# A change to a kernel

A Trainium2 kernel in Tile. Each change is traced through the code before it is run; then its result is given, and at the end why.

## The inputs

From the reference program:

~~~python
D_MODEL = 1024
BATCH = 1
SEQ = 512
DEPTH = 2
N_HEADS = 16
HEAD_DIM = D_MODEL // N_HEADS
N_KV_HEADS = 4
GROUP = N_HEADS // N_KV_HEADS
ROT_DIM = HEAD_DIM // 4
ROPE_THETA = 500000.0
WINDOW = 128
BLOCK = 128
CONV_WIDTH = D_MODEL
CONV_K = 3
D_FF = -(-8 * D_MODEL // (3 * 256)) * 256
Q_W = N_HEADS * HEAD_DIM
KV_W = N_KV_HEADS * HEAD_DIM
IN_COLS = Q_W + 2 * KV_W + 3 * CONV_WIDTH + 2 * D_MODEL
RMS_EPS = 1e-6
NEG_INF = -1e30
kernel_name = "hybrid_gated_swa_shortconv_encoder"
_drawn_inputs = setup_inputs
def setup_inputs(seed: int = 0) -> dict:
    key = jax.random.key(seed)
    ks = jax.random.split(key, 16)
    f32 = jnp.float32
    def nrm(k, shape, fan_in):
        return jax.random.normal(k, shape, f32) * (fan_in ** -0.5)
    def gain(k):
        return 1.0 + 0.05 * jax.random.normal(k, (DEPTH, D_MODEL), f32)
    return {
        "x": jax.random.normal(ks[0], (BATCH, SEQ, D_MODEL), f32),
        "g_pre_mix": gain(ks[1]),
        "w_in": nrm(ks[2], (DEPTH, D_MODEL, IN_COLS), D_MODEL),
        "attn_sink": 0.5 * jax.random.normal(ks[3], (DEPTH, N_HEADS), f32),
        "conv_w": nrm(ks[4], (DEPTH, CONV_K, CONV_WIDTH), CONV_K),
        "w_attn_proj": nrm(ks[5], (DEPTH, Q_W, D_MODEL), Q_W),
        "w_conv_proj": nrm(ks[6], (DEPTH, CONV_WIDTH, D_MODEL), CONV_WIDTH),
        "w_out": nrm(ks[7], (DEPTH, D_MODEL, D_MODEL), D_MODEL),
        "g_post_mix": gain(ks[8]),
        "g_pre_ffn": gain(ks[9]),
        "w_gate": nrm(ks[10], (DEPTH, D_MODEL, D_FF), D_MODEL),
        "w_up": nrm(ks[11], (DEPTH, D_MODEL, D_FF), D_MODEL),
        "w_down": nrm(ks[12], (DEPTH, D_FF, D_MODEL), D_FF),
        "g_post_ffn": gain(ks[13]),
    }
def setup_inputs(seed=0):
    import zlib
    import numpy as np
    out = dict(_drawn_inputs(seed))
    spreads = {}
    factors = {'attn_sink': 8.0}
    for name, (base, spread) in spreads.items():
        noise = np.random.default_rng([zlib.crc32(name.encode()), seed]).standard_normal(out[name].shape)
        drawn = base * np.exp(spread * noise) if base else spread * noise
        out[name] = __import__('jax').numpy.asarray(drawn.astype(out[name].dtype))
    for name, factor in factors.items():
        out[name] = (out[name] * factor).astype(out[name].dtype)
    return out
~~~

## The kernel

This version passes the check below. Parts that the changes do not touch are left out, as marked.

~~~python
from contextlib import ExitStack
import numpy as np
import concourse.bass as bass
import concourse.tile as tile
from concourse import mybir
from concourse.masks import make_identity
from concourse._compat import with_exitstack
F32 = mybir.dt.float32
F32R = mybir.dt.float32r
BF16 = mybir.dt.bfloat16
AF = mybir.ActivationFunctionType
ALU = mybir.AluOpType
P = 128
D = 1024
T = 512
KT = D // P
NT = T // P
DEPTH = 2
HEADS = 16
HD = 64
KV = 4
GROUP = HEADS // KV
ROT = HD // 4
DFF = 2816
FT = DFF // P
EPS = 1e-6
AHEAD = 5
FAR = 8
LEAD = 12
NEG = -1e30
THETA = 500000.0
# ... lines 32 to 54 left out
SWAP = [(i + ROT // 2) % ROT if i < ROT else i for i in range(32)]
@with_exitstack
def encoder(ctx: ExitStack, tc: tile.TileContext, a, out):
    nc = tc.nc
    cp = ctx.enter_context(tc.tile_pool(name="cp", bufs=1))
    wp = ctx.enter_context(tc.tile_pool(name="wp", bufs=1))
    up = ctx.enter_context(tc.tile_pool(name="up", bufs=1))
    sp = ctx.enter_context(tc.tile_pool(name="sp", bufs=1))
    pp = ctx.enter_context(tc.tile_pool(name="pp", bufs=8, space=bass.MemoryType.PSUM))
    E = mybir.EngineType
    def in_order(*engines):
        return tc.manual_schedule(engines=set(engines))
    names = {}
    def nm(s):
        names[s] = names.get(s, -1) + 1
        return f"{s}_{names[s]}"
    def bank():
        return pp.tile([P, 512], F32, tag="bank", name=nm("bank"))
    def unit(shape, dtype=F32R):
        return up.tile(shape, dtype, tag="u4", bufs=22, name=nm("u4"))
    def t4(shape, dtype=F32):
        return sp.tile(shape, dtype, tag="t4", bufs=6, name=nm("t4"))
    def t2(shape, dtype=F32):
        return sp.tile(shape, dtype, tag="t2", bufs=6, name=nm("t2"))
    def small(n, s="sm"):
        return sp.tile([P, n], F32, tag=s, bufs=4, name=nm(s))
    ident = cp.tile([P, P], F32, name="ident")
    make_identity(nc, ident)
    half = cp.tile([P, 1], F32, name="half")
    nc.vector.memset(half, -0.5)
    tab = cp.tile([P, 2 * T + 3 * P], F32, name="tab")
    cos, sin, mask = tab[:, :T], tab[:, T : 2 * T], tab[:, 2 * T :]
    sink = cp.tile([P, DEPTH * HEADS], F32, name="sink")
    cw = cp.tile([P, DEPTH, 3, KT], F32, name="cw")
    cw_rows = sp.tile([DEPTH * 3 * KT, P], F32, tag="t2", bufs=6, name="cw_rows")
    def load_constants():
        nc.sync.dma_start(tab, a["tab"])
        nc.sync.dma_start(sink, a["attn_sink"].rearrange("l h -> (l h)").partition_broadcast(P))
        nc.sync.dma_start(cw_rows, a["conv_w"].rearrange("l j (c p) -> (l j c) p", p=P))
    def taps():
        pt = bank()
        rows = DEPTH * 3 * KT
        nc.tensor.transpose(pt[:, :rows], cw_rows, ident[:rows, :rows])
        nc.vector.tensor_copy(cw.rearrange("p l j c -> p (l j c)"), pt[:, :rows])
    xd = [tc.dram_tile([T, D], F32, name=f"xd{i}") for i in range(2 * DEPTH - 1)]
    def split_w(raw, h, lo, eng=nc.vector):
        nc.scalar.copy(h, raw)
        eng.tensor_tensor(out=lo, in0=raw, in1=h.bitcast(F32), op=ALU.subtract)
    def split_by_dma(h, lo, src):
        nc.scalar.copy(h, src)
        nc.scalar.activation(lo, src, AF.Copy, scale=-1.0)
        nc.gpsimd.dma_start(out=lo.bitcast(F32), in_=src, accum_op=ALU.add)
    def raw_tile():
        return wp.tile([P, 1024], F32, tag="raw", bufs=3, name=nm("raw"))
    def load_cols(w, c0, n, k0=0):
        raw = raw_tile()
        k = 1024 // n
        nc.sync.dma_start(
            raw.rearrange("p (k c) -> p k c", k=k),
            w[k0 * P : (k0 + k) * P, c0 : c0 + n].rearrange("(k p) c -> p k c", p=P),
        )
        return raw
    def hl_tile():
        return wp.tile([P, 2, 512], F32R, tag="hl", bufs=8, name=nm("hl"))
    def split_cols(raw, n):
        tiles = []
        for hf in range(2):
            hl = hl_tile()
            split_w(raw[:, hf * 512 : hf * 512 + 512], hl[:, 0], hl[:, 1])
            tiles.append(hl.rearrange("p a (k c) -> p a k c", c=n))
        per = 512 // n
        return lambda part, k: tiles[k // per][:, part, k % per]
    def w_cols(w, c0):
        return split_cols(load_cols(w, c0, P), P)
    def w_rows(w, k, resident):
        raw = raw_tile()
        nc.sync.dma_start(raw, w[k * P : (k + 1) * P, :])
        halves = []
        for hf in range(2):
            hl = unit([P, 2, 512]) if resident else hl_tile()
            split_w(raw[:, hf * 512 : hf * 512 + 512], hl[:, 0], hl[:, 1])
            halves.append(hl)
        return halves
    def mm3(acc, wh, wl, xh, xl, first, last, goes_on=False):
        nc.tensor.matmul(acc, wh, xl, start=first, stop=False, skip_group_check=goes_on)
        nc.tensor.matmul(acc, wl, xh, start=False, stop=False, skip_group_check=goes_on)
        nc.tensor.matmul(acc, wh, xh, start=False, stop=last, skip_group_check=goes_on)
    def gemm_steps(w, c0, xs):
        hl = w_cols(w, c0)
        acc = bank()
        for k in range(KT):
            mm3(acc, hl(0, k), hl(1, k), xs(k, 0), xs(k, 1), k == 0, k == KT - 1)
            yield
        return acc
    def run(steps):
        while True:
            try:
                next(steps)
            except StopIteration as e:
                return e.value
    def gemm(w, c0, xs):
        return run(gemm_steps(w, c0, xs))
    def gemm_half(accs, hls, xs, h):
        ts = slice(h * 256, h * 256 + 256)
        for acc, hl in zip(accs, hls):
            for k in range(KT):
                mm3(acc[:, ts], hl(0, k), hl(1, k), xs(k, 0)[:, ts], xs(k, 1)[:, ts], k == 0, k == KT - 1)
    def split_to(h, lo, src):
        nc.scalar.copy(h, src)
        nc.vector.tensor_tensor(out=lo, in0=src, in1=h.bitcast(F32), op=ALU.subtract)
    def g_tile(g):
        t = t4([P, D])
        nc.sync.dma_start(t, g.partition_broadcast(P))
        return t
    def rstd(ss):
        v = small(1, "v")
        nc.vector.tensor_scalar(v, ss, EPS, None, op0=ALU.add)
        return inv_sqrt(v)
    def inv_sqrt(v):
        r = small(1, "r")
        nc.gpsimd.tensor_tensor(out=r, in0=v, in1=half, op=ALU.pow)
        return r
    def square_sum(src, n):
        junk = t2([P, n], BF16)
        s = small(1, "ss")
        nc.scalar.activation(junk, src, AF.Square, scale=1.0 / 32.0, accum_out=s)
        return s
    def scale_rows(x, r, g):
        nc.vector.scalar_tensor_tensor(x, x, r, g, op0=ALU.mult, op1=ALU.mult)
    def pre_norm(x, g, xs):
        r = rstd(square_sum(x, D))
        nc.vector.scalar_tensor_tensor(xs, x, r, g, op0=ALU.mult, op1=ALU.mult)
    def turn(t, xs, hT):
        ts = slice(t * P, (t + 1) * P)
        for hf in range(2):
            pt = bank()
            for j in range(4):
                nc.tensor.transpose(
                    pt[:, j * P : (j + 1) * P], xs[:, (4 * hf + j) * P : (4 * hf + j + 1) * P], ident
                )
            ks = slice(4 * hf, 4 * hf + 4)
            split_to(hT[:, 0, ks, ts], hT[:, 1, ks, ts], pt.rearrange("p (k c) -> p k c", k=4))
    def post_norm(accs, x, g, f, store=None):
        cs = [slice(hf * 512, hf * 512 + 512) for hf in range(2)]
        with in_order(E.DVE):
# ... lines 200 to 207 left out
            for c in cs[::-1] if store else [slice(0, D)]:
                nc.vector.scalar_tensor_tensor(x[:, c], f[:, c], r, x[:, c], op0=ALU.mult, op1=ALU.add)
                if store:
                    store(c)
    def down(w, n, keep, act, after, turned, ahead=lambda: None):
        accs = [[bank() for _ in range(2)] for _ in range(NT)]
        def step(t, k, hf, hl, ak):
            ts = slice(t * P, (t + 1) * P)
            mm3(accs[t][hf], ak[0][:, ts], ak[1][:, ts], hl[:, 0], hl[:, 1], k == 0, k == n - 1)
        for k in range(n - keep):
            halves, ak = w_rows(w, k, False), act(k)
            for t in range(NT):
                for hf in range(2):
                    step(t, k, hf, halves[hf], ak)
        kept = [(act(k), w_rows(w, k, True)) for k in range(n - keep, n)]
        ahead()
        for t in range(NT):
            for hf in range(2):
                for i, (ak, halves) in enumerate(kept):
                    step(t, n - keep + i, hf, halves[hf], ak)
                if hf == 0 and t > 1:
                    turned(t - 2)
            after(t, accs[t])
    def h_tile():
        return up.tile([P, 2, KT, T], F32R, tag="h", bufs=1, name=nm("h"))
    def xs_of(hT):
        return lambda k, part: hT[:, part, k, :]
    TH = T // 2
    KH = KT // 2
    def row_of(op, k):
        n = KH // len(op)
        return op[k // n][:, :, k % n]
    def put_parts(op, src, split, cs=slice(0, TH)):
        n = KH // len(op)
        for i, x in enumerate(op):
            split(x[:, 0, :, cs], x[:, 1, :, cs], src[:, i * n : i * n + n])
    class Mixed:
        def __init__(self, hT):
            self.part = {
                (i, j): tuple(hT[:, part, i * KH : i * KH + KH, j * TH : j * TH + TH] for part in range(2))
                for i in range(2) for j in range(2)
            }
            whole = lambda i, j: [hT[:, :, i * KH : i * KH + KH, j * TH : j * TH + TH]]
            self.ops = {1: whole(0, 0), 2: whole(1, 0), 3: whole(1, 1), 7: whole(0, 1)}
        def op(self, p):
            return self.ops[p]
        def sums(self):
            def whole(i, j):
                h, lo = (x.bitcast(F32) for x in self.part[i, j])
                x = t4([P, KH, TH])
                nc.vector.tensor_tensor(out=x, in0=h, in1=lo, op=ALU.add)
                return x
            def put(p, x):
                if p not in self.ops:
                    self.ops[p] = [unit([P, 2, KH // 2, TH]) for _ in range(2)]
                put_parts(self.ops[p], x, split_to)
            x12 = whole(0, 1)
            x11 = whole(0, 0)
            nc.vector.tensor_tensor(out=x11, in0=x11, in1=x12, op=ALU.subtract)
            put(5, x11)
            x22 = whole(1, 1)
            nc.vector.tensor_tensor(out=x12, in0=x22, in1=x12, op=ALU.subtract)
            nc.vector.scalar_tensor_tensor(x22, x22, -1.0, x11, op0=ALU.mult, op1=ALU.subtract)
            put(6, x22)
            put(7, x12)
            x21 = whole(1, 0)
            nc.vector.scalar_tensor_tensor(x21, x22, -1.0, x21, op0=ALU.mult, op1=ALU.subtract)
            put(4, x21)
    class Rights:
        def __init__(self):
            self.h = up.tile([P, 4, 2, KH, TH], F32R, tag="h", bufs=1, name=nm("h"))
            self.ops = {p: [self.h[:, i]] for i, p in enumerate((1, 2, 3, 5))}
            self.x = {}
        def op(self, p):
            if p not in self.ops:
                self.ops[p] = [unit([P, 2, KH // 2, TH]) for _ in range(2)]
            return self.ops[p]
        def full(self, name):
            if name not in self.x:
                self.x[name] = unit([P, KH, TH], F32)
            return self.x[name]
        def turn(self, t, xs):
            cs = slice(t % 2 * P, t % 2 * P + P)
            pts = []
            for hf in range(2):
                pt = bank()
                for j in range(4):
                    nc.tensor.transpose(
                        pt[:, j * P : (j + 1) * P], xs[:, (4 * hf + j) * P : (4 * hf + j + 1) * P], ident
                    )
                pts.append(pt.rearrange("p (k c) -> p k c", k=KH))
            if t < 2:
                for p, name, pt in ((1, "11", pts[0]), (2, "21", pts[1])):
                    x = self.full(name)[:, :, cs]
                    nc.scalar.copy(x, pt)
                    self.put(p, x, cs)
                return
            x11, x22, x12 = (self.full(n)[:, :, cs] for n in ("11", "22", "12"))
            nc.vector.tensor_tensor(out=x11, in0=x11, in1=pts[0], op=ALU.subtract)
            self.put(5, x11, cs)
            nc.scalar.copy(x22, pts[1])
            nc.vector.tensor_tensor(out=x12, in0=x22, in1=pts[0], op=ALU.subtract)
        def put(self, p, src, cs):
            put_parts(self.op(p), src, split_by_dma if p in (7, 4) else split_to, cs)
        def sums(self, t):
            cs = slice(t % 2 * P, t % 2 * P + P)
            x11, x21, x22, x12 = (self.full(n)[:, :, cs] for n in ("11", "21", "22", "12"))
            self.put(3, x22, cs)
            nc.vector.scalar_tensor_tensor(x22, x22, -1.0, x11, op0=ALU.mult, op1=ALU.subtract)
            self.put(6, x22, cs)
            self.put(7, x12, cs)
            nc.vector.scalar_tensor_tensor(x21, x22, -1.0, x21, op0=ALU.mult, op1=ALU.subtract)
            self.put(4, x21, cs)
    class Pair:
        wide = False
        by_dma = ()
        def __init__(self, r, w0, c0, w1, c1):
            self.r, self.at = r, ((w0, c0), (w1, c1))
            self.raw, self.hl, self.done, self.halves = [None, None], {}, set(), 0
        def load(self, n, raw):
            self.raw[n] = raw
            w, c = self.at[n]
            nc.sync.dma_start(
                raw.rearrange("p (k c) -> p k c", k=KT), w[:, c : c + P].rearrange("(k p) c -> p k c", p=P)
            )
        def need(self, p):
            if self.raw[0] is None:
                self.load(0, raw_tile())
            if self.raw[1] is None and p not in (2, 1):
                self.load(1, unit([P, 1024], F32))
        def prep(self, p):
            if p in self.done:
                return
            if p == 3:
                self.prep(6)
            self.done.add(p)
            self.need(p)
            l11, l12 = self.raw[0][:, :512], self.raw[0][:, 512:]
            if p not in (2, 1):
                l21, l22 = self.raw[1][:, :512], self.raw[1][:, 512:]
            if p == 5:
                self.sums = [t2([P, 512]) for _ in range(2)]
            add = lambda out, x, y: nc.vector.tensor_tensor(out=out, in0=x, in1=y, op=ALU.add)
            if p == 2:
                src = l12
            elif p == 1:
                src = l11
            elif p == 4:
                src = l22
            elif p == 5:
                src = self.sums[0]
                add(src, l21, l22)
            elif p == 6:
                src = self.sums[1]
                add(src, self.sums[0], l11)
            elif p == 3:
                src = self.sums[0]
                add(src, self.sums[1], l12)
            else:
                src = self.sums[1]
                add(src, l11, l21)
            hl = hl_tile()
            if p in self.by_dma:
                split_by_dma(hl[:, 0], hl[:, 1], src)
            else:
                split_w(src, hl[:, 0], hl[:, 1])
            self.hl[p] = hl.rearrange("p a (k c) -> p a k c", c=P)
        def product(self, p):
            if p in (2, 5) and self.wide:
                acc = bank()
                if p == 2:
                    self.b = acc
                else:
                    self.c = acc
            elif p == 2:
                two = bank()
                self.a, self.b = two[:, :TH], two[:, TH:]
            elif p == 5:
                self.c = bank()[:, :TH]
            elif p == 1:
                if self.wide:
                    self.a = bank()
                self.v = t4([P, 4, TH])
                self.out0, self.out1 = (self.v[:, i : i + 2].rearrange("p a t -> p (a t)") for i in (2, 0))
            acc = self.b if p == 2 else self.c if p in (5, 3) else self.a
            hl, op, new = self.hl.pop(p), self.r.op(p), p in (2, 1, 5)
            for k in range(KH):
                x = row_of(op, k)
                if self.wide:
                    nc.tensor.matmul(
                        acc.rearrange("p (a t) -> p a t", a=2), hl[:, 0, k], x,
                        start=new and k == 0, stop=False, skip_group_check=True,
                    )
                    nc.tensor.matmul(
                        acc[:, :TH], hl[:, 1, k], x[:, 0], start=False, stop=k == KH - 1, skip_group_check=True
                    )
                else:
                    mm3(acc, hl[:, 0, k], hl[:, 1, k], x[:, 0], x[:, 1], new and k == 0, k == KH - 1, not new)
            if p == 2:
                return
            v0, v1, v2, v3 = (self.v[:, i] for i in range(4))
            if p == 1:
                self.total(v0, self.a)
                self.plus(v2, v0, self.b)
            elif p == 5:
                self.total(v1, self.c)
            elif p in (6, 3):
                if p == 6:
                    self.total(v0, self.a)
                self.halves += 1
                if self.halves == 2:
                    self.plus(v3, v0, self.c)
                    self.first()
            elif p == 7:
                if self.wide:
                    nc.vector.tensor_tensor(out=v1, in0=self.a[:, TH:], in1=v1, op=ALU.add)
                nc.vector.scalar_tensor_tensor(v1, self.a[:, :TH], -1.0, v1, op0=ALU.mult, op1=ALU.subtract)
            elif p == 4:
                if self.wide:
                    self.total(v0, self.a)
                    self.a = v0
                self.second()
        def total(self, v, acc):
            if self.wide:
                nc.scalar.copy(v, acc[:, TH:])
                nc.vector.tensor_tensor(out=v, in0=acc[:, :TH], in1=v, op=ALU.add)
            else:
                nc.scalar.copy(v, acc)
        def plus(self, out, x, acc):
            nc.vector.tensor_tensor(out=out, in0=acc[:, :TH], in1=x, op=ALU.add)
            if self.wide:
                nc.vector.tensor_tensor(out=out, in0=acc[:, TH:], in1=out, op=ALU.add)
        def first(self):
            pass
        def second(self):
            pass
    EARLY = 5
    READY = 3
    def orders(n, early):
        after = {1: 2, 6: 1, 7: 6, 4: 7, 3: 5}
        seq, at, opened = [], {}, 0
        def free(i, p):
            before = after.get(p)
            if before is None:
                return True
            if (i, before) not in at:
                return False
            return p == 1 or len(seq) - at[i, before] >= 3
        for i in range(early):
            seq += [(i, 2), (i, 1)]
            at[i, 2], at[i, 1] = len(seq) - 2, len(seq) - 1
        for i, p in ((0, 5), (1, 5)) if early < 3 else ((0, 5), (1, 5), (2, 5), (0, 3), (1, 3)):
            at[i, p] = len(seq)
            seq.append((i, p))
        opened = early
        while len(seq) < 7 * n:
            left = [i for i in range(opened) if (i, 4) not in at]
            pick = next(
                ((i, p) for i in left for p in (5, 6, 3, 7, 4) if (i, p) not in at and free(i, p) and (p != 4 or (i, 3) in at)), None
            )
            if opened < n and (len(left) < 2 or pick is None):
                for p in (2, 1):
                    at[opened, p] = len(seq)
                    seq.append((opened, p))
                opened += 1
                continue
            if pick is None:
                pick = next((i, p) for i in left for p in (5, 6, 3, 7, 4) if (i, p) not in at)
            at[pick] = len(seq)
            seq.append(pick)
        return seq
    def run_pairs(pairs, seq, before=lambda n: None):
        for n, (i, p) in enumerate(seq):
            before(n)
            for j, q in seq[n : n + 2 * AHEAD]:
                pairs[j].need(q)
            for j, q in seq[n : n + FAR]:
                if q in pairs[j].by_dma:
                    pairs[j].prep(q)
            for j, q in seq[n : n + AHEAD]:
                pairs[j].prep(q)
            pairs[i].product(p)
    hT = h_tile()
    g = t4([P, D])
    normed = [t4([P, D]) for _ in range(NT)]
    xsrc = a["x"]
    seq, gate_seq = orders(FT, EARLY), orders(KT, 2)
    for l in range(DEPTH):
        w_in = a["w_in"][l]
        xs = xs_of(hT)
        def rope(acc):
            r1, r2 = t2([P, T]), t2([P, T])
            nc.vector.stream_shuffle(r2, acc, SWAP)
            nc.vector.tensor_tensor(out=r1, in0=acc, in1=cos, op=ALU.mult)
            nc.vector.tensor_tensor(out=r2, in0=r2, in1=sin, op=ALU.mult)
            nc.vector.tensor_tensor(out=r1, in0=r1, in1=r2, op=ALU.add)
            return r1
        lo_p, hi_p = slice(0, HD), slice(HD, P)
        kk = []
        def key_tile(acc):
            kr = rope(acc)
            for own, other in ((lo_p, hi_p), (hi_p, lo_p)):
                u = unit([P, 2, T])
                nc.scalar.copy(u[own, 0], kr[own])
                nc.scalar.copy(u[other, 0], kr[own])
                for to in (own, other):
                    nc.vector.tensor_tensor(out=u[to, 1], in0=kr[own], in1=u[own, 0].bitcast(F32), op=ALU.subtract)
                kk.append(u)
        vv = [unit([P, 2, KV, 2, HD]) for _ in range(2)]
        va = [None] * NT
        def value_product(t, ks=range(KT)):
            if ks[0] == 0:
                va[t] = bank()[:, : KV * HD]
            ts = slice(t * P, (t + 1) * P)
            for k in ks:
                h = hv[k // 4]
                mm3(va[t], xs(k, 0)[:, ts], xs(k, 1)[:, ts], h(0, k % 4), h(1, k % 4), k == 0, k == KT - 1)
        def value_split(t):
            dst = vv[t // 2][:, t % 2]
            split_to(dst[:, :, 0], dst[:, :, 1], va[t].rearrange("p (g d) -> p g d", g=KV))
        def value_tile(t):
            value_product(t)
            value_split(t)
        if l == 0:
            with in_order(E.PE, E.Activation, E.DVE, E.Pool, E.SP):
                idle = bank()
                def warm(n):
                    for _ in range(n):
                        nc.tensor.transpose(idle[:, :P], ident, ident)
                warm(30)
                raws = []
                for t in range(NT):
                    nc.sync.dma_start(normed[t], a["x"][t * P : (t + 1) * P, :])
                    if t == 0:
                        nc.sync.dma_start(g, a["g_pre_mix"][0].partition_broadcast(P))
# ... lines 543 to 589 left out
        for acc in ka:
            key_tile(acc)
        qs = [None] * KT
        def query_tile(n):
            acc = yield from gemm_steps(w_in, Q0 + n * P, xs)
            qr = rope(acc)
            u = unit([P, 2, T])
            for i, (own, other) in enumerate(((lo_p, hi_p), (hi_p, lo_p))):
                nc.scalar.copy(u[own, i], qr[own])
                nc.vector.tensor_tensor(out=u[other, i], in0=qr[own], in1=u[own, i].bitcast(F32), op=ALU.subtract)
            qs[n] = u
        def blocks(b):
            return max(b - 1, 0), min(b + 1, NT - 1)
# ... lines 603 to 645 left out
        def weights(at, n):
            pt = bank()
            for i, p in enumerate(at["p"]):
                nc.tensor.transpose(pt[:, i * P : (i + 1) * P], p[:, n * P : (n + 1) * P], ident)
            hl = t4([P, 2, T], F32R)
            split_to(hl[:, 0], hl[:, 1], pt)
            at["hl"] = hl
        def values(at, n):
# ... lines 654 to 658 left out
            v = vv[kb // 2][:, kb % 2, g].rearrange("p a d -> p (a d)")
            for part in range(2):
                nc.tensor.matmul(
                    o, v, hl[:, 1 - part], start=n == 0 and part == 0, stop=kb == hi_b and part == 1
                )
            if kb < hi_b:
                return
            ov = o.rearrange("p (n i c) -> p n i c", n=2, i=2)
            tmp = t2([P, 2, P])
            r = t2([P, 2, P])
            with in_order(E.Activation, E.DVE):
                nc.scalar.copy(tmp[lo_p], ov[hi_p, :, 0])
                nc.scalar.copy(tmp[hi_p], ov[lo_p, :, 1])
                nc.vector.tensor_tensor(out=r[hi_p], in0=ov[hi_p, :, 1], in1=tmp[hi_p], op=ALU.add)
                nc.vector.tensor_tensor(out=r[lo_p], in0=ov[lo_p, :, 0], in1=tmp[lo_p], op=ALU.add)
            for n in range(2):
                u = qs[2 * g + n]
                split_to(u[:, 0, b * P : (b + 1) * P], u[:, 1, b * P : (b + 1) * P], r[:, n])
        cy = [None] * KT
        held = {}
        def conv_job(c, which):
            if which == 0:
                acc = yield from gemm_steps(w_in, CX0 + c * P, xs)
                cx = t2([P, T])
                nc.scalar.copy(cx, acc)
                held["cx"] = cx
            elif which == 1:
                acc = yield from gemm_steps(w_in, CC0 + c * P, xs)
                u = t2([P, T + 2])
                nc.gpsimd.memset(u[:, 0:1], 0.0)
                nc.gpsimd.memset(u[:, T + 1 : T + 2], 0.0)
                nc.vector.tensor_tensor(out=u[:, 1 : T + 1], in0=acc, in1=held["cx"], op=ALU.mult)
                y = t2([P, T])
                nc.scalar.activation(y, u[:, :T], AF.Copy, scale=cw[:, l, 0, c : c + 1])
                for j in (1, 2):
                    nc.vector.scalar_tensor_tensor(
                        y, u[:, j : j + T], cw[:, l, j, c : c + 1], y, op0=ALU.mult, op1=ALU.add
                    )
                held["y"] = y
            else:
                acc = yield from gemm_steps(w_in, CB0 + c * P, xs)
                y = held["y"]
                nc.vector.tensor_tensor(out=y, in0=acc, in1=y, op=ALU.mult)
                u = unit([P, 2, T])
                split_to(u[:, 0], u[:, 1], y)
                cy[c] = u
        yc = [None] * KT
        def conv_proj(m):
            acc = yield from gemm_steps(a["w_conv_proj"][l], m * P, lambda k, part: cy[k][:, part])
            if m % 2 == 0:
                held["yc"] = unit([P, 2, T], F32)
            yc[m] = held["yc"][:, m % 2]
            nc.scalar.copy(yc[m], acc)
        def products():
            for c in range(KT):
                if 2 + c < KT:
                    yield from query_tile(2 + c)
                for i in range(3):
                    yield from conv_job(c, i)
            for m in range(KT):
                yield from conv_proj(m)
        units = [{"unit": (g, b)} for g in range(KV) for b in range(NT)]
        pieces = [[lambda: scores(units[0], 0)], [lambda: (scores(units[0], 2), softmax(units[0]))], [], [], []]
        behind = None
        for i, at in enumerate(units):
            lo_b, hi_b = blocks(at["unit"][1])
            ahead = units[i + 1] if i + 1 < len(units) else None
            for n in range(hi_b - lo_b + 1):
                first, second = [], []
                if behind:
                    second.append(lambda f=behind: values(*f))
                if ahead and n == 0:
                    first.append(lambda ahead=ahead: scores(ahead, 0))
                second.append(lambda at=at, n=n: weights(at, n))
                if ahead and n == 0:
                    second.append(lambda ahead=ahead: (scores(ahead, 2), softmax(ahead)))
                pieces += [first, second]
                behind = (at, n)
        pieces += [[], [lambda: values(*behind)]]
        for n in range(2):
            run(query_tile(n))
        steps = products()
        total, done = (KT - 2 + 4 * KT) * KT, 0
        for _ in range(LEAD):
            next(steps)
        total -= LEAD
        for i, piece in enumerate(pieces):
            for f in piece:
                f()
            while done * len(pieces) < total * (i + 1):
                next(steps, None)
                done += 1
        run(steps)
        mix, ya = [None] * KT, [None] * KT
        mixed = Mixed(hT)
        class Gates(Pair):
            by_dma = (4,)
            def first(self):
                nc.scalar.activation(self.out0, self.out0, AF.Sigmoid)
                nc.vector.tensor_tensor(out=self.out0, in0=self.out0, in1=ya[self.m], op=ALU.mult)
            def second(self):
                m, out = self.m, self.out1
                nc.scalar.activation(out[:, :TH], self.a, AF.Sigmoid, scale=-1.0)
                nc.scalar.activation(out[:, TH:], out[:, TH:], AF.Sigmoid)
                nc.vector.tensor_tensor(out=out, in0=out, in1=yc[m], op=ALU.mult)
                nc.vector.tensor_tensor(out=out, in0=out, in1=self.out0, op=ALU.add)
                u = unit([P, 2, T])
                split_to(u[:, 0], u[:, 1], out)
                mix[m] = u
        gates = []
        for m in range(KT):
            gates.append(Gates(mixed, w_in, GA0 + m * P, w_in, GB0 + m * P))
            gates[m].m = m
        mixed.sums()
        for m in range(KT):
            acc = gemm(a["w_attn_proj"][l], m * P, lambda k, part: qs[k][:, part])
            if m % 2 == 0:
                held["ya"] = t4([P, 2, T]) if m < KT // 2 else unit([P, 2, T], F32)
            ya[m] = held["ya"][:, m % 2]
            nc.scalar.copy(ya[m], acc)
        run_pairs(gates, gate_seq)
        r = Rights()
        gpo, gpr = g_tile(a["g_post_mix"][l]), g_tile(a["g_pre_ffn"][l])
        src, dst = xsrc, xd[2 * l]
        normed2 = [None] * NT
        def after_mix(t, accs):
            x, f = t4([P, D]), t4([P, D])
            nc.sync.dma_start(x, src[t * P : (t + 1) * P, :])
            post_norm(accs, x, gpo, f)
            nc.sync.dma_start(dst[t * P : (t + 1) * P, :], x)
            pre_norm(x, gpr, f)
            normed2[t] = f
            if t == 1:
                for p in (2, 1):
                    pairs[READY].prep(p)
        act = [None] * FT
        class Gated(Pair):
            def first(self):
                nc.scalar.activation(self.out0, self.out0, AF.Silu)
            def second(self):
                f = self.f
                if f % 2 == 0:
                    held["act"] = unit([P, 2, T], F32)
                out = act[f] = held["act"][:, f % 2]
                nc.vector.scalar_tensor_tensor(
                    out[:, :TH], self.a, -1.0, self.out0[:, :TH], op0=ALU.mult, op1=ALU.mult
                )
                nc.gpsimd.tensor_tensor(out=out[:, TH:], in0=self.v[:, 1], in1=self.out0[:, TH:], op=ALU.mult)
        pairs = []
        for f in range(FT):
            pairs.append(Gated(r, a["w_gate"][l], f * P, a["w_up"][l], f * P))
            pairs[f].f = f
            if READY <= f < EARLY:
                pairs[f].by_dma = (2, 1)
            if f >= EARLY:
                pairs[f].by_dma, pairs[f].wide = (4, 2), True
        def ahead():
            for i in range(READY):
                pairs[i].load(0, raw_tile())
            pairs[0].load(1, unit([P, 1024], F32))
            for i in range(READY, EARLY):
                pairs[i].load(0, unit([P, 1024], F32))
            pairs[1].load(1, unit([P, 1024], F32))
            for i, p in seq[: 2 * READY]:
                pairs[i].prep(p)
        with in_order(E.Pool):
            down(
                a["w_out"][l], KT, 5, lambda k: (mix[k][:, 0], mix[k][:, 1]), after_mix,
                lambda t: r.turn(t, normed2[t]), ahead,
            )
            for p in (2, 1):
                pairs[READY + 1].prep(p)
        xsrc = dst
        def turn_rest(n):
            if n == 1:
                r.turn(2, normed2[2])
                pairs[0].prep(5)
            if n == 2 * EARLY - 2:
                r.turn(3, normed2[3])
                pairs[1].prep(5)
                r.sums(2)
                r.sums(3)
        run_pairs(pairs, seq, turn_rest)
        last = l == DEPTH - 1
        gpo = g_tile(a["g_post_ffn"][l])
        if not last:
            hT = h_tile()
            gpr = g_tile(a["g_pre_mix"][l + 1])
        src, dst = xsrc, out if last else xd[2 * l + 1]
        normed = [None] * NT
        def after_ffn(t, accs):
            x, f = t4([P, D]), t4([P, D])
            nc.sync.dma_start(x, src[t * P : (t + 1) * P, :])
            if last:
                ts = slice(t * P, (t + 1) * P)
                post_norm(accs, x, gpo, f, lambda c: (nc.scalar if c.start else nc.sync).dma_start(dst[ts, c], x[:, c]))
                return
            post_norm(accs, x, gpo, f)
            nc.sync.dma_start(dst[t * P : (t + 1) * P, :], x)
            pre_norm(x, gpr, f)
            normed[t] = f
        def turned(t):
            if not last:
                turn(t, normed[t], hT)
        def parts_of(k):
            u = unit([P, 2, T])
            split_to(u[:, 0], u[:, 1], act[k])
            return u[:, 0], u[:, 1]
        down(a["w_down"][l], FT, 6, parts_of, after_ffn, turned)
        xsrc = dst
_INS = [
    "x", "g_pre_mix", "w_in", "attn_sink", "conv_w", "w_attn_proj", "w_conv_proj", "w_out",
    "g_post_mix", "g_pre_ffn", "w_gate", "w_up", "w_down", "g_post_ffn",
]
def kernel(**inputs):
    import concourse.bacc as bacc
    from concourse.bass_utils import run_bass_kernel_spmd as run
    nc = bacc.Bacc("TRN2", target_bir_lowering=False, num_devices=1)
    arrays, aps = {}, {}
    for name in _INS:
# ... lines 879 to 882 left out
        aps[name] = nc.dram_tensor(f"in_{name}_dram", v.shape, mybir.dt.from_np(v.dtype), kind="ExternalInput").ap()
    tab = shape_constants()
    arrays["tab_dram"] = tab
    aps["tab"] = nc.dram_tensor("tab_dram", tab.shape, F32, kind="ExternalInput").ap()
    out = nc.dram_tensor("out_0_dram", (T, D), F32, kind="ExternalOutput").ap()
# ... lines 888 to 892 left out
~~~

## The check

Each version is built for the chip and then run in the instruction-level simulator with its race detector on. The run must end, and the outputs must be finite and agree with the reference within bounds. A version can fail by a data race, a semaphore race, a deadlock, NaN or inf, wrong values, a read of memory that it has not written, or a refusal by the build. The simulator fills memory that was never written with NaN and refuses most reads of bytes that still belong to an earlier tile. Tile gives a tile its slot at its first write; tiles of one tag take their slots in the order in which the code first writes them, while other ready work may be reordered; a deadlock over slots is found when the kernel is built.

## Change 1, to the kernel above

~~~diff
--- before.py
+++ after.py
@@ -96,6 +96,7 @@
         rows = DEPTH * 3 * KT
         nc.tensor.transpose(pt[:, :rows], cw_rows, ident[:rows, :rows])
         nc.vector.tensor_copy(cw.rearrange("p l j c -> p (l j c)"), pt[:, :rows])
+    ycd = [tc.dram_tile([P, KT, T], F32, name=f"ycd{i}") for i in range(DEPTH)]
     xd = [tc.dram_tile([T, D], F32, name=f"xd{i}") for i in range(2 * DEPTH - 1)]
     def split_w(raw, h, lo, eng=nc.vector):
         nc.scalar.copy(h, raw)
@@ -320,6 +321,7 @@
             self.put(4, x21, cs)
     class Pair:
         wide = False
+        tiles = 1
         by_dma = ()
         def __init__(self, r, w0, c0, w1, c1):
             self.r, self.at = r, ((w0, c0), (w1, c1))
@@ -340,6 +342,8 @@
                 return
             if p == 3:
                 self.prep(6)
+            if p == 7:
+                self.prep(3)
             self.done.add(p)
             self.need(p)
             l11, l12 = self.raw[0][:, :512], self.raw[0][:, 512:]
@@ -373,31 +377,27 @@
                 split_w(src, hl[:, 0], hl[:, 1])
             self.hl[p] = hl.rearrange("p a (k c) -> p a k c", c=P)
         def product(self, p):
-            if p in (2, 5) and self.wide:
-                acc = bank()
-                if p == 2:
-                    self.b = acc
-                else:
-                    self.c = acc
-            elif p == 2:
-                two = bank()
-                self.a, self.b = two[:, :TH], two[:, TH:]
-            elif p == 5:
-                self.c = bank()[:, :TH]
+            if p == 2:
+                self.ab = bank()
+                self.b = self.ab if self.wide else self.ab[:, TH:]
             elif p == 1:
-                if self.wide:
-                    self.a = bank()
+                self.a = bank() if self.wide else self.ab[:, :TH]
                 self.v = t4([P, 4, TH])
                 self.out0, self.out1 = (self.v[:, i : i + 2].rearrange("p a t -> p (a t)") for i in (2, 0))
+            elif p == 5:
+                self.c = bank() if self.wide else bank()[:, :TH]
             acc = self.b if p == 2 else self.c if p in (5, 3) else self.a
             hl, op, new = self.hl.pop(p), self.r.op(p), p in (2, 1, 5)
+            wide = acc.shape[-1] == T
+            if wide:
+                for k in range(KH):
+                    nc.tensor.matmul(
+                        acc.rearrange("p (a t) -> p a t", a=2), hl[:, 0, k], row_of(op, k),
+                        start=new and k == 0, stop=False, skip_group_check=True,
+                    )
             for k in range(KH):
                 x = row_of(op, k)
-                if self.wide:
-                    nc.tensor.matmul(
-                        acc.rearrange("p (a t) -> p a t", a=2), hl[:, 0, k], x,
-                        start=new and k == 0, stop=False, skip_group_check=True,
-                    )
+                if wide:
                     nc.tensor.matmul(
                         acc[:, :TH], hl[:, 1, k], x[:, 0], start=False, stop=k == KH - 1, skip_group_check=True
                     )
@@ -419,23 +419,23 @@
                     self.plus(v3, v0, self.c)
                     self.first()
             elif p == 7:
-                if self.wide:
-                    nc.vector.tensor_tensor(out=v1, in0=self.a[:, TH:], in1=v1, op=ALU.add)
-                nc.vector.scalar_tensor_tensor(v1, self.a[:, :TH], -1.0, v1, op0=ALU.mult, op1=ALU.subtract)
+                if wide:
+                    nc.vector.tensor_tensor(out=v1, in0=acc[:, TH:], in1=v1, op=ALU.add)
+                nc.vector.scalar_tensor_tensor(v1, acc[:, :TH], -1.0, v1, op0=ALU.mult, op1=ALU.subtract)
             elif p == 4:
-                if self.wide:
-                    self.total(v0, self.a)
+                if wide:
+                    self.total(v0, acc)
                     self.a = v0
                 self.second()
         def total(self, v, acc):
-            if self.wide:
+            if acc.shape[-1] == T:
                 nc.scalar.copy(v, acc[:, TH:])
                 nc.vector.tensor_tensor(out=v, in0=acc[:, :TH], in1=v, op=ALU.add)
             else:
                 nc.scalar.copy(v, acc)
         def plus(self, out, x, acc):
             nc.vector.tensor_tensor(out=out, in0=acc[:, :TH], in1=x, op=ALU.add)
-            if self.wide:
+            if acc.shape[-1] == T:
                 nc.vector.tensor_tensor(out=out, in0=acc[:, TH:], in1=out, op=ALU.add)
         def first(self):
             pass
@@ -443,7 +443,8 @@
             pass
     EARLY = 5
     READY = 3
-    def orders(n, early):
+    SOON = 2
+    def orders(n, early, lag):
         after = {1: 2, 6: 1, 7: 6, 4: 7, 3: 5}
         seq, at, opened = [], {}, 0
         def free(i, p):
@@ -452,7 +453,7 @@
                 return True
             if (i, before) not in at:
                 return False
-            return p == 1 or len(seq) - at[i, before] >= 3
+            return p == 1 or len(seq) - at[i, before] >= lag
         for i in range(early):
             seq += [(i, 2), (i, 1)]
             at[i, 2], at[i, 1] = len(seq) - 2, len(seq) - 1
@@ -465,7 +466,7 @@
             pick = next(
                 ((i, p) for i in left for p in (5, 6, 3, 7, 4) if (i, p) not in at and free(i, p) and (p != 4 or (i, 3) in at)), None
             )
-            if opened < n and (len(left) < 2 or pick is None):
+            if opened < n and (len(left) < (2 if opened == n - 1 else 2) or pick is None):
                 for p in (2, 1):
                     at[opened, p] = len(seq)
                     seq.append((opened, p))
@@ -481,17 +482,24 @@
             before(n)
             for j, q in seq[n : n + 2 * AHEAD]:
                 pairs[j].need(q)
-            for j, q in seq[n : n + FAR]:
-                if q in pairs[j].by_dma:
-                    pairs[j].prep(q)
-            for j, q in seq[n : n + AHEAD]:
-                pairs[j].prep(q)
+            for far in (True, False):
+                left = FAR if far else AHEAD
+                for j, q in seq[n : n + FAR]:
+                    left -= pairs[j].tiles
+                    if left < 0:
+                        break
+                    if not far or q in pairs[j].by_dma:
+                        pairs[j].prep(q)
             pairs[i].product(p)
     hT = h_tile()
     g = t4([P, D])
     normed = [t4([P, D]) for _ in range(NT)]
     xsrc = a["x"]
-    seq, gate_seq = orders(FT, EARLY), orders(KT, 2)
+    seq = orders(FT, EARLY, 3)
+    merge_seq = []
+    for n, item in enumerate(orders(KT, 2, 3)):
+        tiles = range(5) if n == 0 else [5 + (n - 20) // 12] if n >= 20 and (n - 20) % 12 == 0 else []
+        merge_seq += [(KT + m, 0) for m in tiles if m < KT] + [item]
     for l in range(DEPTH):
         w_in = a["w_in"][l]
         xs = xs_of(hT)
@@ -702,13 +710,11 @@
                 u = unit([P, 2, T])
                 split_to(u[:, 0], u[:, 1], y)
                 cy[c] = u
-        yc = [None] * KT
         def conv_proj(m):
             acc = yield from gemm_steps(a["w_conv_proj"][l], m * P, lambda k, part: cy[k][:, part])
-            if m % 2 == 0:
-                held["yc"] = unit([P, 2, T], F32)
-            yc[m] = held["yc"][:, m % 2]
-            nc.scalar.copy(yc[m], acc)
+            y = t2([P, T])
+            nc.scalar.copy(y, acc)
+            nc.sync.dma_start(ycd[l][:, m], y)
         def products():
             for c in range(KT):
                 if 2 + c < KT:
@@ -749,10 +755,41 @@
                 next(steps, None)
                 done += 1
         run(steps)
-        mix, ya = [None] * KT, [None] * KT
+        mix, ya, yc = [None] * KT, [None] * KT, [None] * KT
         mixed = Mixed(hT)
+        class Projected:
+            by_dma, tiles = (), 2
+            def __init__(self, m):
+                self.m, self.raw, self.hl = m, None, None
+            def need(self, p):
+                if self.raw is None:
+                    self.raw = load_cols(a["w_attn_proj"][l], self.m * P, P)
+            def prep(self, p):
+                self.need(p)
+                if self.hl is None:
+                    self.hl = split_cols(self.raw, P)
+            def product(self, p):
+                m = self.m
+                if m % 2 == 0:
+                    held["ya"] = unit([P, 2, T], F32)
+                ya[m] = held["ya"][:, m % 2]
+                acc = bank()
+                for k in range(KT):
+                    mm3(acc, self.hl(0, k), self.hl(1, k), qs[k][:, 0], qs[k][:, 1], k == 0, k == KT - 1)
+                nc.scalar.copy(ya[m], acc)
+        def parts_of(x):
+            u = unit([P, 2, T])
+            split_to(u[:, 0], u[:, 1], x)
+            return u[:, 0], u[:, 1]
         class Gates(Pair):
-            by_dma = (4,)
+            by_dma, wide = (4, 2, 1), True
+            def product(self, p):
+                super().product(p)
+                m = self.m
+                if p == 2 and m % 2 == 0:
+                    u = unit([P, 2, T], F32)
+                    nc.sync.dma_start(u, ycd[l][:, m : m + 2])
+                    yc[m], yc[m + 1] = u[:, 0], u[:, 1]
             def first(self):
                 nc.scalar.activation(self.out0, self.out0, AF.Sigmoid)
                 nc.vector.tensor_tensor(out=self.out0, in0=self.out0, in1=ya[self.m], op=ALU.mult)
@@ -761,22 +798,20 @@
                 nc.scalar.activation(out[:, :TH], self.a, AF.Sigmoid, scale=-1.0)
                 nc.scalar.activation(out[:, TH:], out[:, TH:], AF.Sigmoid)
                 nc.vector.tensor_tensor(out=out, in0=out, in1=yc[m], op=ALU.mult)
-                nc.vector.tensor_tensor(out=out, in0=out, in1=self.out0, op=ALU.add)
-                u = unit([P, 2, T])
-                split_to(u[:, 0], u[:, 1], out)
-                mix[m] = u
+                if m < SOON:
+                    nc.vector.tensor_tensor(out=out, in0=out, in1=self.out0, op=ALU.add)
+                    mix[m] = parts_of(out)
+                    return
+                if (m - SOON) % 2 == 0:
+                    held["mix"] = unit([P, 2, T], F32)
+                mix[m] = held["mix"][:, (m - SOON) % 2]
+                nc.vector.tensor_tensor(out=mix[m], in0=out, in1=self.out0, op=ALU.add)
         gates = []
         for m in range(KT):
             gates.append(Gates(mixed, w_in, GA0 + m * P, w_in, GB0 + m * P))
             gates[m].m = m
         mixed.sums()
-        for m in range(KT):
-            acc = gemm(a["w_attn_proj"][l], m * P, lambda k, part: qs[k][:, part])
-            if m % 2 == 0:
-                held["ya"] = t4([P, 2, T]) if m < KT // 2 else unit([P, 2, T], F32)
-            ya[m] = held["ya"][:, m % 2]
-            nc.scalar.copy(ya[m], acc)
-        run_pairs(gates, gate_seq)
+        run_pairs(gates + [Projected(m) for m in range(KT)], merge_seq)
         r = Rights()
         gpo, gpr = g_tile(a["g_post_mix"][l]), g_tile(a["g_pre_ffn"][l])
         src, dst = xsrc, xd[2 * l]
@@ -823,7 +858,7 @@
                 pairs[i].prep(p)
         with in_order(E.Pool):
             down(
-                a["w_out"][l], KT, 5, lambda k: (mix[k][:, 0], mix[k][:, 1]), after_mix,
+                a["w_out"][l], KT, 5, lambda k: mix[k] if k < SOON else parts_of(mix[k]), after_mix,
                 lambda t: r.turn(t, normed2[t]), ahead,
             )
             for p in (2, 1):
@@ -860,11 +895,7 @@
         def turned(t):
             if not last:
                 turn(t, normed[t], hT)
-        def parts_of(k):
-            u = unit([P, 2, T])
-            split_to(u[:, 0], u[:, 1], act[k])
-            return u[:, 0], u[:, 1]
-        down(a["w_down"][l], FT, 6, parts_of, after_ffn, turned)
+        down(a["w_down"][l], FT, 6, lambda k: parts_of(act[k]), after_ffn, turned)
         xsrc = dst
 _INS = [
     "x", "g_pre_mix", "w_in", "attn_sink", "conv_w", "w_attn_proj", "w_conv_proj", "w_out",
~~~

### Trace

1. The diff, hunk by hunk.
 - `ycd`: two new DRAM tiles [128, 8, 512].
 - `Pair`: `tiles = 1`, and `prep(7)` now calls `prep(3)` first.
 - `product`: banks for `a`, `b`, `c` chosen per pair; high matmuls all issued before low ones; width read from `acc.shape[-1]`. `total` and `plus` follow.
 - `orders` gains `lag`; `2 if opened == n - 1 else 2` is still 2.
 - `run_pairs`: look-ahead weighted by `tiles`. `merge_seq` mixes in items (8+m, 0).
 - `conv_proj`: result goes through `t2` to `ycd`, no longer to u4.
 - `Projected`, `parts_of`, wide `Gates` with `by_dma` (4,2,1), `yc` reloaded, `mix` kept as F32 pairs from m=2. The `ya` loop is removed.
 - Both `down` calls take their operands through `parts_of`.

2. `product`, narrow pairs (feed-forward f<5). p=2: `self.ab` bank, `b` = columns 256–511. p=1: `a` = columns 0–255 of that bank, with start=True. The Trainium skill's PSUM page says such a start clears the written bits of the whole bank × quadrants, not data. Is `b` accumulated afterwards? Only p=2 writes `b`, so its data stands. `c` has its own bank.

3. `product`, wide. `acc` is [128,512], so `wide` is true. The first k=0 matmul covers all 512 columns with start=True for p in (2,1,5); the later high matmuls and then the low ones into `acc[:, :TH]` accumulate. The terms are wh·xh and wh·xl in the two halves and wl·xh in the left half: the same three. For gates `row_of` gives `hT[:, :, k, 0:256]`-like views [128,2,256], matching `acc.rearrange("p (a t) -> p a t", a=2)`, 512 columns and one bank.

4. Wide results. `total` copies the right half and adds the left, so each vector op has one PSUM input, as the PSUM page requires. p=4 sets `self.a = v0`; `second` then runs Sigmoid in place on v0, while `out[:, TH:]` is v1, left by p=7 as −(sum)−v1. Algebra unchanged.

5. Gate order by hand, `orders(8,2,3)`: 0:(0,2) 1:(0,1) 2:(1,2) 3:(1,1) 4:(0,5) 5:(1,5) 6:(0,6) 7:(0,3) 8:(1,6) 9:(0,7) 10:(1,3) 11:(1,7) 12:(0,4) 13,14: gate 2 opens, 15:(1,4) 16,17: gate 3 opens, 18:(2,5) … 24:(3,3) 25:(2,4) 26,27: gate 4 … 38:(4,4) 39,40: gate 6, 41:(5,3) 42:(5,7) 43:(6,5) 44:(6,6) 45:(5,4) 46,47: gate 7 … 55:(7,4). In `merge_seq`, P0–P4 take positions 0–4, P5 position 25, P6 38, P7 51.

6. Is `ya[m]` set before `first` reads it? Gate 0's `first` falls at (0,3), position 12; P0 is position 0. Gate 5: (5,3), position 48, after P5 at 25. Gate 6: (6,3), index 48, position 56, after P6. Gate 7: index 53, after P7 at 51. Every read has its writer earlier.

7. `yc`: p=2 of an even gate loads `ycd[l][:, m : m + 2]`; the odd gate's `second` comes later. All eight `conv_proj` stores precede it in code through `run(steps)`, and Tile orders the DRAM tile's write and read, as it must for `xd`.

8. Does `prep(7)` overwrite `sums[1]` before 3 reads it? The new call forbids it. `prep(3)` needs `sums` from 5, which precedes 6 and 3 in every gate (20 before 23 and 24 for gate 3). At most two gates hold sums: 4 of 6 `t2`.

9. `hl`, 8 slots. The far window stops at weight 8, counted from the current item, so prepared but unconsumed tiles never exceed 8. At step 0: P0 and P1 prepared (4 tiles), P2 would make `left` negative. For feed-forward pairs `tiles` is 1, which gives the old windows of 8 and 5.

10. `raw`, 3 slots, first-write order P0–P4, G0, G1, G2, G3, P5, G4, P6, G5, G6, P7, G7. At step 0 `need` asks for seven loads. P3's load waits for P0's split, which depends on no later load. A gate holds its raw until `prep(7)`: G0 position 14, G1 16, G2 28, G3 34, G4 42, G5 49. G3 (position 21) takes G0's slot, P5 (25) takes G1's, P7 takes G4's. No cycle.

11. u4, 22 slots: the tightest place. qs (8) live to P7; operands 5, 6, 4 of `Mixed` (6) live to the end. Eight remain.
 - Position 20: ya23, ya45, raw1 of gates 2 and 3, mix0, yc23, mix1: 7.
 - Position 34: ya45, mix0, mix1, yc23, raw1 of gate 4, mix23, yc45, raw1 of gate 5: 8.
 - Position 38: yc23 has died at 37, ya67 arrives: 8.
 - Position 41: raw1 of gate 4 has died, raw1 of gate 6 arrives: 8.
 - Position 45, (4,4): `held["mix"] = unit(...)` for gates 4 and 5 is a ninth; at 46 yc67 is a tenth.

12. Is that a deadlock? mix45 needs one release. raw1 of gate 5 is last read by `prep(4)` of gate 5, coded at step 47 (window 47–50, P7, 52, 53 = 8). That prep needs an `hl` slot, hence earlier products, and ScalarE plus the accumulating DMA. Product (6,2) at 46 reads `hl`, hT and a bank, none of which waits on mix45. So the prep is ready work that may overtake the waiting vector add. yc67 then needs ya45, freed by `first` of gate 5 after (5,3) at 48; (6,1) needs a `t4` for v6 (v4, v5, v6 of 6 slots), and neither it nor (5,3) needs yc67. raw1 of gate 7 (step 49) waits for P7's release of qs or for gate 5's `second`; P7 needs raw, `hl` and a bank, all loaded from earlier requests. yc67's first reader is gate 6's `second`, later still. The waits form a chain, not a loop; the cost is a stall.

13. Banks. Two open wide gates hold at most a and c each, plus one b and one `Projected` acc: 6 of 8. The initial pair gives a, b, a, b at most, and each b is read out at its p=1.

14. `down` for w_out: k=0,1 tuples, k=2 `parts_of(mix[2])`, kept k=3–7 with 5 part units and 10 halves = 15, plus 4 from `ahead` = 19, the same 19 as with mix units. Each F32 mix pair dies as its second `parts_of` runs, before `ahead`. `in_order(E.Pool)` gains no Pool instruction from `parts_of`, which uses ScalarE and VectorE.

15. `split_by_dma` for gate p=2 and 1: `lo` = −rounded, then the Pool DMA adds the raw source. Accumulation is legal only from GpSimd by the DMA page, and it is issued there; its read of raw holds the raw slot until it lands.

16. Left-out parts of `values`, `scores` and `softmax` come earlier and are not altered. Weighing: no bad read or bank overlap was found. The riskiest point is u4 at position 45, asking for 23 of 22; it closes because `self.prep`'s reads of gate 5's raw1 and the ya45 readers do not depend on mix45. The riskiest new access, the `ycd` reload, is closed by the tracked `nc.sync.dma_start(ycd[l][:, m], y)`. The forecast is a pass, with deadlock as the remaining doubt.

Verdict before the run: it passes the check (chance of passing: 78 in 100).

### Result

The version passed the check. It also gave the right result on a Trainium2 chip.

## Why change 1 passed

A near version deadlocked:

~~~text
DeadlockException: Deadlock detected!
Tile raw_47_3290 (needed by I-3291, InstDMACopy from kernel.py::113) is waiting for a slot of tag 'raw' of pool 'wp' (bufs=3); all of that tag's slots are held by raw_44_3284, raw_45_3286, raw_46_3288.
If the tiles on a line above must be live at the same time, raise bufs= for their tag or give some of them another tag.
  line 919, in kernel: with tile.TileContext(nc) as tc:
~~~

From that version to this one (the hunks that bear on the fault; 6 others are left out):

~~~diff
--- before.py
+++ after.py
@@ -322,4 +322,5 @@
     class Pair:
         wide = False
+        tiles = 1
         by_dma = ()
         def __init__(self, r, w0, c0, w1, c1):
@@ -486,9 +483,12 @@
             for j, q in seq[n : n + 2 * AHEAD]:
                 pairs[j].need(q)
-            for j, q in seq[n : n + FAR]:
-                if q in pairs[j].by_dma:
-                    pairs[j].prep(q)
-            for j, q in seq[n : n + AHEAD]:
-                pairs[j].prep(q)
+            for far in (True, False):
+                left = FAR if far else AHEAD
+                for j, q in seq[n : n + FAR]:
+                    left -= pairs[j].tiles
+                    if left < 0:
+                        break
+                    if not far or q in pairs[j].by_dma:
+                        pairs[j].prep(q)
             pairs[i].product(p)
     hT = h_tile()
@@ -759,5 +759,5 @@
         mixed = Mixed(hT)
         class Projected:
-            by_dma = ()
+            by_dma, tiles = (), 2
             def __init__(self, m):
                 self.m, self.raw, self.hl = m, None, None
~~~

The easiest break was the first trip of `run_pairs` over `merge_seq`. `need` asks for `raw` tiles in the order P0–P4, gate 0, gate 1, on three slots, so gate 0's load waits for P2's split to release its raw.

The rule is the task's: tiles of one tag are first written in code order. The near version's far loop ran first, over `seq[n : n + FAR]`: P0–P4, (0,2), (0,1), (1,2). The near version's `by_dma` line for `Gates` is not printed (the passing version has `(4, 2, 1)`); with any set that holds 2 this loop prepared at least (0,2) and (1,2), so their `hl` tiles came before P0's. Gate 0's split needs its raw, queued behind P3 and P4. P3's raw needs P0's split, whose `hl` must follow gate 0's. That is a cycle. The message shows `raw_47` waiting on `raw_44`–`raw_46`, likely P3 behind P0–P2; the exact numbering depends on left-out loads.

`by_dma, tiles = (), 2` with `left -= pairs[j].tiles` breaks it. At step 0 the far count runs 6, 4, 2, 0, −2 and stops at P4; the near count prepares P0 and P1. Step 1 prepares P2. Only step 2 reaches (0,2), whose raw can take P2's slot.

The trace in hindsight. The forecast was right. Steps 9 and 10 decided it: the two-tile weight stops the window before any gate, and "P3's load waits for P0's split, which depends on no later load" is true. Neither step saw that `hl` first-write order is what makes this matter, so the key risk was closed only partly.

Step 10 is false in "until `prep(7)`: G0 position 14, G1 16, G2 28, G3 34, G4 42, G5 49". Those are the positions of product 7; with the window `prep(7)` is coded at steps 10, 12, 25, 30, 39 and 45. The conclusion survives.

Step 9's "never exceed 8" holds for the gates only. Before the feed-forward `run_pairs`, `ahead`, `after_mix` and the `prep` loop after `down` together code ten `hl` tiles ahead of the first product, so the ninth waits for a product to free a slot. The change does not touch this, and it closes no cycle.

The pass settles step 12's u4 doubt for the build. Step 16 named the left-out parts without resting on them.

To carry over. When a look-ahead prepares some items before nearer ones, check the first-write order of the output tag against the load order of the input tag: an early split must not need an input slot that only a later-written split can free.
